# A change to a kernel

A Trainium2 kernel in Tile. Each change is traced through the code before it is run; then its result is given, and at the end why.

## The inputs

From the reference program:

~~~python
D_MODEL = 1024
BATCH = 1
SEQ = 512
DEPTH = 2
CTX_LEN = 256
GRID_W = 64
Q_BLOCK = 128
ROPE_THETA = 10000.0
EPS = 1e-6
F_GROUPS = 4
F_GROUP_DIM = 128
F_WIDTH = F_GROUPS * F_GROUP_DIM
MLA_HEADS = 8
MLA_Q_RANK = 256
MLA_KV_RANK = 256
MLA_NOPE_DIM = 64
MLA_ROPE_DIM = 32
MLA_QK_DIM = MLA_NOPE_DIM + MLA_ROPE_DIM
MLA_V_DIM = 64
MLA_WIDTH = MLA_HEADS * MLA_V_DIM
GQA_HEADS = 8
GQA_KV_HEADS = 2
GQA_GROUP = GQA_HEADS // GQA_KV_HEADS
GQA_HEAD_DIM = 64
GQA_WIDTH = GQA_HEADS * GQA_HEAD_DIM
GQA_KV_WIDTH = GQA_KV_HEADS * GQA_HEAD_DIM
N_BRANCHES = 3
D_FF = 4 * D_MODEL
N_MOD = 6
KV_COLS = MLA_KV_RANK + MLA_ROPE_DIM + 2 * GQA_KV_WIDTH
KV_SPLITS = (MLA_KV_RANK, MLA_KV_RANK + MLA_ROPE_DIM, MLA_KV_RANK + MLA_ROPE_DIM + GQA_KV_WIDTH)
REST_SPLITS = (F_WIDTH, F_WIDTH + MLA_Q_RANK, F_WIDTH + MLA_Q_RANK + GQA_WIDTH)
IN_COLS = KV_COLS + F_WIDTH + MLA_Q_RANK + GQA_WIDTH + N_BRANCHES * D_MODEL
kernel_name = "hybrid_fourier_mla_gqa_dit_prefix"
def setup_inputs(seed: int = 0) -> dict:
    key = jax.random.key(seed)
    ks = iter(jax.random.split(key, 32))
    def nrm(shape, scale):
        return jax.random.normal(next(ks), shape, jnp.float32) * scale
    def gain(shape):
        return 1.0 + nrm(shape, 0.02)
    L, D = DEPTH, D_MODEL
    beta = (8.0 * DEPTH) ** -0.25
    return {
        "x": nrm((BATCH, SEQ, D), 1.0),
        "c": nrm((BATCH, D), 1.0),
        "ctx": nrm((BATCH, CTX_LEN, D), 1.0),
        "c_ctx": nrm((D,), 1.0),
        "w_ada": nrm((L, D, N_MOD * D), 0.5 * D ** -0.5),
        "b_ada": nrm((L, N_MOD * D), 0.01),
        "w_in": nrm((L, D, IN_COLS), D ** -0.5),
        "b_gate": nrm((L, N_BRANCHES * D), 0.01),
        "mla_q_g": gain((L, MLA_Q_RANK)),
        "mla_kv_g": gain((L, MLA_KV_RANK)),
        "w_uq": nrm((L, MLA_Q_RANK, MLA_HEADS * MLA_QK_DIM), MLA_Q_RANK ** -0.5),
        "w_uk": nrm((L, MLA_KV_RANK, MLA_HEADS * MLA_NOPE_DIM), MLA_KV_RANK ** -0.5),
        "w_uv": nrm((L, MLA_KV_RANK, MLA_HEADS * MLA_V_DIM), MLA_KV_RANK ** -0.5),
        "gqa_q_g": gain((L, GQA_HEAD_DIM)),
        "gqa_k_g": gain((L, GQA_HEAD_DIM)),
        "w_fo": nrm((L, F_WIDTH, D), F_WIDTH ** -0.5),
        "w_mo": nrm((L, MLA_WIDTH, D), MLA_WIDTH ** -0.5),
        "w_go": nrm((L, GQA_WIDTH, D), GQA_WIDTH ** -0.5),
        "w_o": nrm((L, D, D), beta * D ** -0.5),
        "ln1_g": gain((L, D)),
        "ln1_b": nrm((L, D), 0.02),
        "w1": nrm((L, D, D_FF), D ** -0.5),
        "w2": nrm((L, D_FF, D), beta * D_FF ** -0.5),
        "ln2_g": gain((L, D)),
        "ln2_b": nrm((L, D), 0.02),
    }
def setup_inputs(seed=0):
    import zlib
    import numpy as np
    out = dict(_drawn_inputs(seed))
    spreads = {}
    factors = {'ctx': 8.0,
     'c_ctx': 5.103,
     'b_ada': 6.855,
     'b_gate': 8.0,
     'mla_q_g': 8.0,
     'mla_kv_g': 8.0,
     'w_uq': 8.0,
     'w_uk': 8.0,
     'w_uv': 2.696,
     'gqa_q_g': 8.0,
     'gqa_k_g': 8.0,
     'w_go': 2.734}
    for name, (base, spread) in spreads.items():
        noise = np.random.default_rng([zlib.crc32(name.encode()), seed]).standard_normal(out[name].shape)
        drawn = base * np.exp(spread * noise) if base else spread * noise
        out[name] = __import__('jax').numpy.asarray(drawn.astype(out[name].dtype))
    for name, factor in factors.items():
        out[name] = (out[name] * factor).astype(out[name].dtype)
    return out
~~~

## The kernel

This version passes the check below. Parts that the changes do not touch are left out, as marked.

~~~python
import itertools
import math
from contextlib import ExitStack
import numpy as np
import concourse.bass as bass
import concourse.tile as tile
from concourse import mybir
F32 = mybir.dt.float32
F32R = mybir.dt.float32r
AF = mybir.ActivationFunctionType
ALU = mybir.AluOpType
AXX = mybir.AxisListType.X
# ... lines 13 to 15 left out
D = 1024
SEQ = 512
# ... lines 18 to 25 left out
OFF_F, OFF_CQ, OFF_QG, OFF_GATE = 544, 1056, 1312, 1824
NGRP = 8
def shape_tables():
# ... lines 29 to 34 left out
    rows = np.repeat(np.arange(SEQ // 64), 64).astype(np.float32)
# ... lines 36 to 74 left out
class Act:
    def __init__(self, *parts):
        self.parts = [p if isinstance(p, list) else [(0, p.shape[1], p)] for p in parts]
    def at(self, part, k, sl=slice(None)):
        for k0, k1, t in self.parts[part]:
            if k0 <= k < k1:
                return t[:, k - k0, sl]
    def cols(self, part, sl):
        return [(k0, k1, t[:, :, sl]) for k0, k1, t in self.parts[part]]
class Build:
    def __init__(self, tc, A):
        self.tc, self.nc, self.A = tc, tc.nc, A
        self.es = ExitStack()
# ... lines 88 to 90 left out
    def pool(self, es, name, bufs=1, space=None, side=None):
        kw = {}
        if space is not None:
            kw["space"] = space
        if side is not None:
            kw["side"] = side
        if space is not DRAM:
            kw["reuse_waits"] = "tile"
        return es.enter_context(self.tc.tile_pool(name=name, bufs=bufs, **kw))
    def t(self, pool, shape, tag, dt=F32, bufs=None):
        self.n += 1
        kw = {} if bufs is None else {"bufs": bufs}
        return pool.tile(list(shape), dt, tag=tag, name=f"{tag}_{self.n}", **kw)
    def raw(self, pieces, shape):
        r = self.t(self.wp, shape, "raw", bufs=3)
        for sl, v in pieces:
            self.nc.sync.dma_start(r[sl], v)
        return r
    def split(self, src, shape):
        nc = self.nc
        hi = self.t(self.wp, shape, "wh", F32R, bufs=self.NW)
        lo = self.t(self.wp, shape, "wl", F32R, bufs=self.NW)
        nc.scalar.copy(hi, src)
        nc.vector.tensor_sub(lo, src, hi.bitcast(F32))
        return hi, lo
    def split_to(self, hi, lo, src):
        self.nc.scalar.copy(hi, src)
        self.nc.vector.tensor_sub(lo, src, hi.bitcast(F32))
    def chain(self, out, terms):
        n = len(terms)
        for i, (l, r) in enumerate(terms):
            self.nc.tensor.matmul(out, l, r, start=(i == 0), stop=(i == n - 1))
    def bank(self):
        return self.t(self.ps, [128, 512], "one", bufs=4)
    def two(self):
        return self.t(self.ps, [128, 2, 512], "two", bufs=2)
    def w(self, name, l):
        return self.A[name][l].rearrange("(k p) n -> p k n", p=128)
    def unitsA(self, view, c0, nchunk, K=8):
        for g in range(0, nchunk, 2):
            us = [tuple(self.t(self.wp, [128, K, 128], x, F32R, bufs=self.NW) for x in ("wh", "wl")) for _ in range(2)]
            for q in range(2):
                ks = slice(q * K // 2, (q + 1) * K // 2)
                r = self.raw([(slice(None), view[:, ks, c0 + g * 128:c0 + (g + 2) * 128])], [128, K // 2, 256])
                for u in range(2):
# ... lines 136 to 141 stand in the diff
        out = []
        for g in range(0, nk, kper):
            n = min(kper, nk - g)
            pieces = []
            c = 0
            for a, b in colpieces:
                pieces.append(((slice(None), slice(None), slice(c, c + b - a)), view[:, k0 + g:k0 + g + n, a:b]))
                c += b - a
            r = self.raw(pieces, [128, n, ncol])
            hi, lo = self.split(r, [128, n, ncol])
            out += [(hi[:, k], lo[:, k]) for k in range(n)]
        return out
    def termsA(self, unit, act, sl=slice(None), K=8):
        hi, lo = unit
        ts = []
        for k in range(K):
            ts += [(hi[:, k, :], act.at(0, k, sl)), (hi[:, k, :], act.at(1, k, sl)), (lo[:, k, :], act.at(0, k, sl))]
        return ts
    def termsB(self, lh, units, cols=slice(None)):
        ts = []
        for k, (hi, lo) in enumerate(units):
            a, b = lh(k)
            ts += [(a, hi[:, cols]), (a, lo[:, cols]), (b, hi[:, cols])]
        return ts
    def rstd(self, ms, n):
# ... lines 167 to 179 stand in the diff
        return mv[:, 0:1], rs
    def neg_mean(self, mu, rs):
        nb = self.t(self.sm, [128, 1], "nb", bufs=2)
        self.nc.vector.scalar_tensor_tensor(nb, mu, -1.0, rs, op0=ALU.mult, op1=ALU.mult)
        return nb
    def modulate(self, x, pool, cols, act, sl, quick):
        nc = self.nc
        mu, rs = self.ln_stats(x)
        nb = self.neg_mean(mu, rs)
        yield
        xn = self.t(pool, [128, D], "xn", bufs=2)
        nc.scalar.activation(xn, x, AF.Identity, bias=nb, scale=rs)
        yield
        ps = self.two()
# ... lines 194 to 196 left out
        for j in range(8):
            src = ps[:, j // 4, (j % 4) * 128:(j % 4 + 1) * 128]
            if quick and j % 2:
                nc.vector.tensor_scalar(h[:, j], src, cols[:, 0, j:j + 1], cols[:, 1, j:j + 1], op0=ALU.mult, op1=ALU.add)
            else:
                nc.scalar.activation(h[:, j], src, AF.Identity, bias=cols[:, 1, j:j + 1], scale=cols[:, 0, j:j + 1])
        yield
        for (k0, k1, hi), (_, _, lo) in zip(act.cols(0, sl), act.cols(1, sl)):
            if quick and k1 - k0 == 8:
                for a in (0, 4):
                    nc.scalar.copy(hi[:, a:a + 4], h[:, a:a + 4])
                    nc.vector.tensor_sub(lo[:, a:a + 4], h[:, a:a + 4], hi[:, a:a + 4].bitcast(F32))
# ... lines 209 to 215 stand in the diff
            if i < n:
                live.append(start(i))
                i += 1
# ... lines 219 to 224 stand in the diff
        nc.sync.dma_start(cc[:, 0, :], A["c"][0].rearrange("(k p) -> p k", p=128))
        nc.scalar.dma_start(cc[:, 1, :], A["c_ctx"].rearrange("(k p) -> p k", p=128))
        th = self.t(self.sm, [128, 2, 8], "th", bufs=1)
        nc.scalar.activation(th, cc, AF.Tanh, scale=0.5)
        s = self.t(self.sm, [128, 2, 8], "silu", bufs=1)
        nc.vector.scalar_tensor_tensor(s, th, 1.0, cc, op0=ALU.add, op1=ALU.mult)
        nc.vector.tensor_scalar_mul(s, s, 0.5)
        self.s = s
    def mod_start(self, pool):
        nc, A = self.nc, self.A
        view = self.w("w_ada", 0)
        ws = {}
        for g in range(4):
            for q in (0, 3, 1, 2):
                w = ws[q, g] = self.t(pool, [128, 2, 512], "ada", bufs=8)
                nc.sync.dma_start(w, view[:, 2 * g:2 * g + 2, q * 512:(q + 1) * 512])
        acc = [self.t(pool, [128, 512], f"macc{s}", bufs=1) for s in range(2)]
        bc = self.t(pool, [128, 16], "bc")
        nc.scalar.dma_start(bc, A["b_ada"][0, 0:2048].rearrange("(k p) -> p k", p=128))
        ps = [self.bank() for _ in range(3)]
        for g in range(4):
            for q in (0, 3, 1, 2):
                w = ws[q, g]
                for e in range(2):
# ... lines 249 to 252 left out
                    for s in range(2):
                        sc = self.s[:, s, k:k + 1]
                        if k == 0:
                            nc.vector.tensor_scalar_mul(acc[s], w[:, e, :], sc)
                        else:
                            nc.vector.scalar_tensor_tensor(acc[s], w[:, e, :], sc, acc[s], op0=ALU.mult, op1=ALU.add)
        pc = self.bank()
# ... lines 260 to 265 left out
        for s in range(2):
            for j in range(4):
                nc.tensor.matmul(cols[:, s, 12 + j:13 + j], acc[s][:, j * 128:(j + 1) * 128], self.onef, start=True, stop=True)
        for s in range(2):
            dst = self.mc[0][0][s]
            nc.vector.tensor_add(dst[:, 1, :], cols[:, s, 0:8], bc[:, 0:8])
            nc.vector.scalar_tensor_tensor(dst[:, 0, :], cols[:, s, 8:16], 1.0, bc[:, 8:16], op0=ALU.add, op1=ALU.add)
    def mod_chunk(self, l, q, streams, pool):
# ... lines 274 to 281 stand in the diff
                for s in range(streams):
                    sc = self.s[:, s, 2 * g + k:2 * g + k + 1]
                    if g == 0 and k == 0:
                        nc.vector.tensor_scalar_mul(acc[s], r[:, k, :], sc)
                    else:
# ... lines 287 to 297 stand in the diff
    def mod_chunks(self, l, qs, pool):
        for q, streams in qs:
            yield from self.mod_chunk(l, q, streams, pool)
    def load_cols(self, l, sub, s):
        nc = self.nc
        o = 3 * sub * D
        dst = self.mc[l][sub][s]
        m = self.mods[l][s]
        nc.sync.dma_start(dst[:, 1, :], m[o:o + D].rearrange("(k p) -> p k", p=128))
        nc.sync.dma_start(dst[:, 0, :], m[o + D:o + 2 * D].rearrange("(k p) -> p k", p=128))
        nc.vector.tensor_scalar_add(dst[:, 0, :], dst[:, 0, :], 1.0)
    def cfg(self, l):
        self.l = l
        if l == 0:
            self.T, self.NB, self.NH, self.NT = TALL, 384, 2, 6
        else:
            self.T, self.NB, self.NH, self.NT = SEQ, 512, 1, 4
        self.TPH = self.NB // 128
    def block(self, shape, dt=F32R, small=False):
        return self.t(self.hbB if small else self.hbA, shape, "hbB" if small else "hbA", dt)
    def where(self, i):
        h, o = divmod(i, self.TPH)
        return h, slice(o * 128, (o + 1) * 128)
    def halves(self):
        return [(h, slice(h * self.NB, (h + 1) * self.NB)) for h in range(self.NH)]
    def tile_list(self):
        return list(range(self.NT)) + ([4, 5] if self.l else [])
    def xrow(self, l, i):
# ... lines 326 to 332 stand in the diff
            fp = self.pool(es, f"f{l}", side="right")
            cd = self.t(fp, [128, 2, 256], "cd", F32R)
            cs = self.t(fp, [128, 2, 2, 4, 258], "cs", F32R)
            if l == 0:
                cc = self.t(fp, [128, 2, 2, 2, 256], "cc", F32R)
            def tables():
                r = self.raw([(slice(None), A["dft_d"])], [128, 256])
                self.split_to(cd[:, 0], cd[:, 1], r)
                for x in range(2):
                    for v in range(2):
                        r = self.raw([(slice(None), A["dft_s"][:, x, 2 * v:2 * v + 2])], [128, 2, 258])
                        self.split_to(cs[:, 0, x, 2 * v:2 * v + 2], cs[:, 1, x, 2 * v:2 * v + 2], r)
                if l == 0:
                    r = self.raw([(slice(None), A["dft_c"])], [128, 2, 2, 256])
                    self.split_to(cc[:, 0], cc[:, 1], r)
            def group(g):
# ... lines 349 to 356 stand in the diff
                yield
                ab = self.block([128, 2, NT, 256], small=True)
                for i in range(0, NT, 2):
                    ps = self.bank().rearrange("p (a b) -> p a b", a=2)
                    for e in range(2):
                        s = slice((i + e) * 128, (i + e + 1) * 128)
                        self.chain(ps[:, e, :], [(u[:, 0, s], cd[:, 0]), (u[:, 0, s], cd[:, 1]), (u[:, 1, s], cd[:, 0])])
                    self.split_to(ab[:, 0, i:i + 2, :], ab[:, 1, i:i + 2, :], ps)
                yield
                pa, pb = self.bank(), self.bank()
                for v, p in ((1, pb), (0, pa)):
# ... lines 368 to 371 left out
                    self.chain(p[:, :258], ts)
# ... lines 373 to 377 left out
                if l == 0:
                    p = self.bank()
# ... lines 380 to 384 left out
                    self.chain(p[:, :256], ts)
                    nc.scalar.copy(f[:, 512:768], p[:, :256])
                nc.sync.dma_start(self.oT[l][0][g], f)
            self.skew(4, group, newest=True)
    def small_proj(self, l, hT, es_mla, es_gqa):
        nc, A = self.nc, self.A
        T, NT = self.T, self.NT
        mp = self.pool(es_mla, f"mla{l}", side="right")
        gp = self.pool(es_gqa, f"gqa{l}", side="right")
# ... lines 394 to 398 left out
        QG = [self.block([128, 8, 384] if l == 0 else [128, 4, 512], small=True) for _ in range(2)]
        self.qgv = (lambda h, i: QG[i // 3][:, h, (i % 3) * 128:(i % 3 + 1) * 128]) if l == 0 else (lambda h, i: QG[h // 4][:, h % 4, i * 128:(i + 1) * 128])
        view = self.w("w_in", l)
        with ExitStack() as es:
            tp = self.pool(es, f"sp{l}")
            def rope_tables(nm, scale):
                rt = self.raw([(slice(None), A["rope_g"])], [128, 2, 6, 64])
                tab = self.t(tp, [128, 2, 6, 64], "tab")
                gr = self.t(tp, [128, 64], "gr", bufs=1)
                nc.sync.dma_start(gr, A[nm][l].partition_broadcast(128))
                if scale != 1.0:
                    nc.vector.tensor_scalar_mul(gr, gr, scale)
                gb = lambda a, b: gr[:, a:b].unsqueeze(1).to_broadcast([128, 6, b - a])
                nc.vector.tensor_tensor(tab[:, 0], rt[:, 0], gb(0, 64), op=ALU.mult)
                nc.vector.tensor_tensor(tab[:, 1, :, 0:32], rt[:, 1, :, 0:32], gb(32, 64), op=ALU.mult)
                nc.vector.tensor_tensor(tab[:, 1, :, 32:64], rt[:, 1, :, 32:64], gb(0, 32), op=ALU.mult)
# ... lines 415 to 509 left out
            def queries(g):
                def f(units, tab, i):
                    ps = proj(units, i, 256)
                    psv = ps[:, :256].rearrange("p (h d) -> p h d", h=4)
                    sq = self.t(tp, [128, 4, 64], "qb", bufs=1)
# ... lines 515 to 542 left out
            ):
                if tabs:
                    tab = rope_tables(*tabs)
                units = self.unitsB(view, 0, 8, cols)
                for i in tiles:
                    nxt = f(units, tab if f is not ckv else None, i)
# ... lines 549 to 554 left out
    def gates(self, l, hT, tp):
        nc, A = self.nc, self.A
# ... lines 557 to 569 left out
        for j, unit, h, sl in order():
# ... lines 571 to 577 left out
        for _ in mods:
# ... lines 579 to 586 left out
        for _ in a:
            pass
    def score_steps(self, hd):
        nc = self.nc
        qf, kf, rs, col = hd["qf"], hd["kf"], hd["rs"], hd["col"]
# ... lines 592 to 610 left out
    def value_steps(self, hd):
        nc = self.nc
        vf, dst = hd["vf"], hd["dst"]
        st = {}
# ... lines 615 to 617 left out
                nc.tensor.transpose(pt[:, i * 128:(i + 1) * 128], hd["ex"][:, i, tt * 128:(tt + 1) * 128], self.ident)
# ... lines 619 to 650 left out
        T = [lambda t=t: tr(t) for t in range(6)]
# ... lines 652 to 656 left out
    def branch_out(self, l, pool, b):
        nc = self.nc
        NB = self.NB
        view = self.w("w_go" if b else "w_fo", l)
        def rows(sl):
# ... lines 662 to 673 left out
        nxt = weights(0)
        store = lambda: None
        for h, sl in self.halves():
            o = rows(sl)
            for j in range(8):
# ... lines 679 to 685 left out
                for k in range(4):
                    for n, (p, q) in enumerate(((0, 0), (0, 1), (1, 0))):
                        nc.tensor.matmul(ps[:, :NB], w[:, p, k], o[:, k, q], start=(k == 0 and n == 0), stop=(k == 3 and n == 2))
                    if k == 1 and (j < 7 or h < self.NH - 1):
                        nxt = weights((j + 1) % 8)
# ... lines 691 to 706 left out
    def run_heads(self, heads, fill, then=None):
# ... lines 708 to 711 left out
        for n in range(len(heads) + 1):
# ... lines 713 to 715 left out
            T, V = self.value_steps(prev) if prev else ([], [])
            T, V, S = T[::-1], V[::-1], S[::-1]
            pop = lambda q: q.pop()() if q else None
# ... lines 719 to 736 left out
    def normalise(self, l, branch, grp, rs, pairs):
        nc = self.nc
        NT, T = self.NT, self.T
# ... lines 740 to 761 left out
    def gqa_heads(self, l):
        NT = self.NT
# ... lines 764 to 776 left out
    def head(self, l, branch, grp, g, qf, kf, vf, prep):
        if g == 0:
            self.grp_state = {"rs": self.t(self.sm, [128, self.NT, 4], "rsum", bufs=2), "pairs": [None, None]}
        st = self.grp_state
# ... lines 781 to 787 left out
    def mla_weights(self, l):
        nc, A = self.nc, self.A
# ... lines 790 to 794 left out
        def weights(p):
            raw = self.t(self.wp, [128, 2, 3, 128], "raw", bufs=3)
# ... lines 797 to 804 left out
    def mla(self, l, ap, fill):
        nc, A = self.nc, self.A
        T, NT, NB = self.T, self.NT, self.NB
        with ExitStack() as es:
            xp = self.pool(es, f"mx{l}", side="right")
            tq = self.t(xp, [128, 2, T], "tq")
            nc.sync.dma_start(tq, A["tq"][:, :, :T])
            kb = [self.t(xp, [128, 2, TALL], f"kb{e}", F32R) for e in range(2)]
            for e in range(2):
                r = slice(64, 128) if e == 0 else slice(0, 64)
                nc.vector.tensor_copy(kb[e][r], self.kr4[r].bitcast(F32))
            V = [self.block([128, 6, 4, 2, 64], small=(l == 1 and g == 1)) for g in range(2)]
            uv, ws, weights = self.uvw
            uv = [(uv[0][:, k], uv[1][:, k]) for k in range(2)]
            for tt in range(6):
                s = slice(tt * 128, (tt + 1) * 128)
                ps = self.bank()
                self.chain(ps, self.termsB(lambda k: (self.ckvT[:, k, 0, s], self.ckvT[:, k, 1, s]), uv))
                for g in range(2):
                    src = ps[:, g * 256:(g + 1) * 256].rearrange("p (h d) -> p h d", h=4)
                    self.split_to(V[g][:, tt, :, 0, :], V[g][:, tt, :, 1, :], src)
            heads = []
            qbs = {}
            def prep(h):
                e = h % 2
                wh, wl = ws[h // 2]
                if e == 0:
                    qbs[h // 2] = self.block([128, 2, 2, T], small=True)
                    for th in range(2):
                        s = slice(th * 384, (th + 1) * 384)
                        ps = self.bank()
# ... lines 836 to 838 left out
                        self.chain(ps[:, :384], ts)
                        for f in range(2):
                            r = slice(f * 64, (f + 1) * 64)
                            self.split_to(kb[f][r, 0, s], kb[f][r, 1, s], ps[r, :384])
                qb = qbs[h // 2]
                for hf, s in self.halves():
                    ps = self.bank()
# ... lines 846 to 848 left out
                    self.chain(ps[:, :NB], ts)
                    qs = self.t(ap, [128, NB], "ot", bufs=2)
                    nc.vector.tensor_tensor(qs, ps[:, :NB], tq[:, e, s], op=ALU.mult)
                    self.split_to(qb[:, e, 0, s], qb[:, e, 1, s], qs)
                if e == 1 and h < 7:
                    weights(h // 2 + 1)
            for h in range(8):
                e = h % 2
                def qf(i, h=h, e=e):
                    s = slice(i * 128, (i + 1) * 128)
                    qb = qbs[h // 2]
                    return [qb[:, e, 0, s], qb[:, e, 0, s], qb[:, e, 1, s]]
                def kf(sl, e=e):
                    return [kb[e][:, 0, sl], kb[e][:, 1, sl], kb[e][:, 0, sl]]
                def vf(tt, h=h):
                    return V[h // 4][:, tt, h % 4].rearrange("p a b -> p (a b)")
                heads.append(self.head(l, 1, h // 4, h % 4, qf, kf, vf, lambda h=h: prep(h)))
            self.run_heads(heads, fill)
# ... lines 867 to 873 stand in the diff
            for jp in range(0, 8, 2):
                hi, lo = gen.next()
                for e in range(2):
                    c = slice(e * 128, (e + 1) * 128)
                    g = self.t(tp, [128, T], "g", bufs=6)
                    nc.sync.dma_start(g, self.gT[l][8 + jp + e])
                    y = self.t(tp, [128, T], "y", bufs=6)
                    nc.sync.dma_start(y, self.yG[l][jp + e])
                    for h, sl in self.halves():
                        ps = self.bank()
                        ts = []
                        for k in range(4):
                            oh, ol = (self.om[k // 2][:, k % 2, part, sl] for part in range(2))
                            ts += [(hi[:, k, c], oh), (hi[:, k, c], ol), (lo[:, k, c], oh)]
                        self.chain(ps[:, :NB], ts)
                        nc.vector.scalar_tensor_tensor(g[:, sl], g[:, sl], 1.0, ps[:, :NB], op0=ALU.add, op1=ALU.mult)
                        nc.vector.tensor_add(y[:, sl], y[:, sl], g[:, sl])
                        mh, ml = M[h].at(0, jp + e), M[h].at(1, jp + e)
                        nc.scalar.activation(mh, y[:, sl], AF.Copy, scale=0.5)
                        nc.vector.scalar_tensor_tensor(ml, y[:, sl], 0.5, mh.bitcast(F32), op0=ALU.mult, op1=ALU.subtract)
        return M
    def unitsM(self, name, l):
        b = self
        view = self.w(name, l)
        class G:
            j = 0
            def next(s):
                c = slice(s.j * 256, (s.j + 1) * 256)
                s.j += 1
                r = b.raw([(slice(None), view[:, :, c])], [128, 4, 256])
                return b.split(r, [128, 4, 256])
        return G()
    def affine_rows(self, pool, name, l):
# ... lines 907 to 915 stand in the diff
        yield
    def alloc_hT2(self):
        if self.l == 0:
            return Act(self.block([128, 8, self.NB]), self.block([128, 8, self.NB]))
        hi = [(k, k + 4, self.block([128, 4, self.NB], small=True)) for k in (0, 4)]
        lo = self.block([128, 8, self.NB])
        return Act(hi, [(0, 4, lo[:, 0:4]), (4, 8, lo[:, 4:8])])
    def out_proj(self, l, M, rp, lp):
        nc, A = self.nc, self.A
        NT = self.NT
# ... lines 926 to 932 stand in the diff
            gm = []
            for s in range(2 if l == 0 else 1):
                g = self.t(lp, [128, 512], f"gm{s}")
                nc.sync.dma_start(g, self.mods[l][s][2 * D + ch * 512:2 * D + (ch + 1) * 512].partition_broadcast(128))
                gm.append(g)
            def part(i):
                h, ts = self.where(i)
                xh = self.t(lp, [128, 512], "xh", bufs=2)
                nc.sync.dma_start(xh, self.xrow(l, i)[:, c])
                ps = self.bank()
                self.chain(ps, self.termsB(lambda k: (M[h].at(0, k, ts), M[h].at(1, k, ts)), units))
                r = rows[i]
                nc.vector.tensor_tensor(r[:, c], ps, gm[0 if i < 4 else 1], op=ALU.mult)
                nc.vector.scalar_tensor_tensor(r[:, c], xh, ALPHA, r[:, c], op0=ALU.mult, op1=ALU.add)
            def last(i):
# ... lines 948 to 954 stand in the diff
                    hT.append(self.alloc_hT2())
                yield from self.modulate(r, lp, self.mc[l][1][0 if i < 4 else 1], hT[h], ts, i == NT - 1)
# ... lines 957 to 966 stand in the diff
        v1, v2 = self.w("w1", l), self.w("w2", l)
        acc = [self.t(rp, [128, D], "r") for _ in range(NT)]
        es = ExitStack()
        up = self.pool(es, f"u{l}")
        mods = self.mod_chunks(1, [(q, 2 if q < 4 else 1) for q in range(12)], up) if l == 0 else iter(())
        gms = []
        def w2_terms(U, units, i, half):
            h, o = divmod(i, self.TPH)
            s = slice(o * 128, (o + 1) * 128)
            return self.termsB(lambda k: (U[h][:, k, 0, s], U[h][:, k, 1, s]), units[half])
        for g in range(NGRP):
            if g % 2 == 0:
# ... lines 979 to 1001 stand in the diff
                for ch in range(2):
                    c = slice(ch * 512, (ch + 1) * 512)
                    units = {ch: self.unitsB(v2, g * gcf, gcf, [(ch * 512, (ch + 1) * 512)])}
                    for i in range(NT):
                        ps = self.bank()
                        self.chain(ps, w2_terms(U, units, i, ch))
                        if i % 3 == 2:
                            next(mods, None)
                        if g == 0:
                            nc.scalar.copy(acc[i][:, c], ps)
                        else:
                            nc.vector.tensor_add(acc[i][:, c], acc[i][:, c], ps)
            if g == NGRP - 3:
                for _ in mods:
                    pass
            if g == NGRP - 2:
                for i in range(NT):
                    if i in (0, 4):
# ... lines 1020 to 1032 stand in the diff
        g2, b2 = self.affine_rows(lp, "ln2_g", l), self.affine_rows(lp, "ln2_b", l)
        units = {ch: self.unitsB(v2, (NGRP - 1) * gcf, gcf, [(ch * 512, (ch + 1) * 512)]) for ch in range(2)}
        def tile(i):
            r = acc[i]
            for ch in range(2):
                c = slice(ch * 512, (ch + 1) * 512)
                ps = self.bank()
                self.chain(ps, w2_terms(U, units, i, ch))
                t = self.t(lp, [128, 512], "yg", bufs=2)
# ... lines 1042 to 1050 stand in the diff
        self.NW = 5
        self.KEEP = 8
        self.LATE = 3
        cp = self.pool(es, "const")
        self.sm = self.pool(es, "small")
        self.wp = self.pool(es, "w")
        self.ps = self.pool(es, "ps", space=PSUM)
        dp = self.pool(es, "dram", space=DRAM)
        self.ident = self.t(cp, [128, 128], "ident")
        nc.scalar.dma_start(self.ident, A["ident"])
# ... lines 1061 to 1073 left out
        self.mods = [[dt([6 * D], f"md{l}{s}") for s in range(2)] for l in range(2)]
        T = [TALL, SEQ]
# ... lines 1076 to 1079 left out
        self.x1 = [[dt([128, D], f"x1{l}{i}") for i in range(T[l] // 128)] for l in range(2)]
        self.xs = [dt([128, D], f"xs{i}") for i in range(4)]
        hb_es = ExitStack()
# ... lines 1083 to 1085 left out
        hT = [Act(self.block([128, 8, 384]), self.block([128, 8, 384])) for _ in range(2)]
        with ExitStack() as e2:
            lp = self.pool(e2, "p1", side="right")
            sf = self.t(lp, [4, 2, 128], "self")
            nc.scalar.dma_start(sf, A["sel"])
            nc.vector.tensor_copy(self.sel, sf)
            self.mod_start(lp)
            xT = [self.block([128, 8, 384], F32, small=True) for _ in range(2)]
            for i in range(6):
                x = self.t(lp, [128, D], "x", bufs=3)
                nc.scalar.dma_start(x, self.xrow(0, i))
                mu, rs = self.ln_stats(x)
                nb = self.neg_mean(mu, rs)
                nc.scalar.activation(x, x, AF.Identity, bias=nb, scale=rs)
# ... lines 1100 to 1103 left out
                nc.scalar.copy(xT[h][:, :, o * 128:(o + 1) * 128], ps.rearrange("p a (b c) -> p (a b) c", b=4))
            fgen = self.unitsA(self.w("w_in", 0), OFF_F, 4)
            first = [next(fgen), next(fgen)]
            for j in range(8):
                for h, segs in ((0, ((0, 384, 0),)), (1, ((0, 128, 0), (128, 384, 1)))):
                    for a, b, s in segs:
                        m = self.mc[0][0][s]
                        nc.gpsimd.tensor_scalar(xT[h][:, j, a:b], xT[h][:, j, a:b], m[:, 0, j:j + 1], m[:, 1, j:j + 1], op0=ALU.mult, op1=ALU.add)
# ... lines 1112 to 1118 stand in the diff
                nt = len(self.tile_list())
                gates = self.gates(l, hT, gtp)
                self.interleave(self.small_proj(l, hT, em, eg), 3 * nt + 2 * self.NT, gates, 24 * self.NH - self.LATE)
                heads = self.gqa_heads(l)
                first_scores = heads[0]["scores"] = self.score_steps(heads[0])
                for _ in range(4):
                    first_scores.pop(0)()
                    next(gates, None)
                for _ in gates:
                    pass
            with ExitStack() as ea:
                ap = self.ap = self.pool(ea, f"at{l}")
                steps, calls = 32 * self.NH, 9 * (7 if l == 0 else 6)
                fill = self.branch_out(l, ap, 0)
                self.run_heads(heads, self.paced(fill, steps, calls), lambda: self.mla_weights(l))
                eg.close()
                fill = itertools.chain(fill, self.branch_out(l, ap, 2))
                self.mla(l, ap, self.paced(fill, steps - self.KEEP, calls))
                for _ in fill:
                    pass
            em.close()
            M = self.merge(l)
            if l == 0:
                for s in range(2):
# ... lines 1143 to 1155 stand in the diff
                for s in range(2):
                    self.load_cols(1, 0, s)
                nxt = {}
                def after(i, r):
                    if i < 4:
                        nc.sync.dma_start(self.xs[i], r)
                    if not nxt:
                        hb_es.close()
                        self.hbA = self.pool(hb_es, "hbA1", bufs=3)
                        nxt["h"] = [Act(self.block([128, 8, 512]), self.block([128, 8, 512]))]
                        c = self.block([128, 2, 8, 256])
                        self.hTc = Act(c[:, 0], c[:, 1])
                    act, j = (nxt["h"][0], i) if i < 4 else (self.hTc, i - 4)
                    yield from self.modulate(r, lp, self.mc[1][0][0 if i < 4 else 1], act, slice(j * 128, (j + 1) * 128), i == 5)
            else:
# ... lines 1171 to 1181 stand in the diff
        "gqa_q_g", "gqa_k_g", "w_fo", "w_mo", "w_go", "w_o", "ln1_g", "ln1_b", "w1", "w2", "ln2_g", "ln2_b"]
def program(nc, arrays):
    A = {n: nc.dram_tensor(f"in_{n}_dram", a.shape, mybir.dt.from_np(a.dtype), kind="ExternalInput").ap() for n, a in arrays.items()}
    A["out"] = nc.dram_tensor("out_0_dram", (1, SEQ, D), F32, kind="ExternalOutput").ap()
    with tile.TileContext(nc) as tc:
        Build(tc, A).run()
def kernel(**inputs):
    import concourse.bacc as bacc
    from concourse.bass_utils import run_bass_kernel_spmd
# ... lines 1191 to 1196 left out
~~~

## The check

Each version is built for the chip and then run in the instruction-level simulator with its race detector on. The run must end, and the outputs must be finite and agree with the reference within bounds. A version can fail by a data race, a semaphore race, a deadlock, NaN or inf, wrong values, a read of memory that it has not written, or a refusal by the build. The simulator fills memory that was never written with NaN and refuses most reads of bytes that still belong to an earlier tile. Tile gives a tile its slot at its first write; tiles of one tag take their slots in the order in which the code first writes them, while other ready work may be reordered; a deadlock over slots is found when the kernel is built.

## Change 1, to the kernel above

~~~diff
--- before.py
+++ after.py
@@ -136,6 +136,14 @@
                     self.split_to(us[u][0][:, ks], us[u][1][:, ks], r[:, :, u * 128:(u + 1) * 128])
             yield us[0]
             yield us[1]
+    def ahead(self, view, c0, n):
+        out = []
+        for u in range(n):
+            r = self.raw([(slice(None), view[:, :, c0 + u * 128:c0 + (u + 1) * 128])], [128, 8, 128])
+            hi, lo = (self.t(self.wx, [128, 8, 128], x, F32R, bufs=self.NX) for x in ("xh", "xl"))
+            self.split_to(hi, lo, r)
+            out.append((hi, lo))
+        return out
     def unitsB(self, view, k0, nk, colpieces):
         ncol = sum(b - a for a, b in colpieces)
         kper = min(1024 // ncol, nk)
@@ -167,13 +175,17 @@
         nc = self.nc
         nc.gpsimd.tensor_scalar_add(ms, ms, EPS)
         nc.gpsimd.tensor_tensor(ms, ms, self.mhalf[:, :n], op=ALU.pow)
-    def ln_stats(self, x):
+    def half_stats(self, x, st, i):
+        self.nc.vector.bn_stats(st[:, i], x[:, i * 512:(i + 1) * 512])
+    def ln_stats(self, x, st=None):
         nc = self.nc
-        st = self.t(self.sm, [128, 2, 6], "st", bufs=2)
+        known = st is not None
+        if not known:
+            st = self.t(self.sm, [128, 2, 6], "st", bufs=2)
         mv = self.t(self.sm, [128, 2], "mv", bufs=3)
         rs = self.t(self.sm, [128, 1], "rs", bufs=3)
-        for i in range(2):
-            nc.vector.bn_stats(st[:, i], x[:, i * 512:(i + 1) * 512])
+        for i in range(known, 2):
+            self.half_stats(x, st, i)
         nc.vector.bn_aggr(mv, st)
         nc.vector.tensor_scalar_add(rs, mv[:, 1:2], EPS)
         nc.gpsimd.tensor_tensor(rs, rs, self.mhalf[:, 0:1], op=ALU.pow)
@@ -209,7 +221,7 @@
             else:
                 nc.scalar.copy(hi, h[:, k0:k1])
                 (nc.vector if quick else nc.gpsimd).tensor_tensor(lo, h[:, k0:k1], hi.bitcast(F32), op=ALU.subtract)
-    def skew(self, n, start, newest=False):
+    def skew(self, n, start, newest=False, fill=iter(())):
         live = []
         i = 0
         while i < n or live:
@@ -219,6 +231,8 @@
             for g in live[::-1] if newest else list(live):
                 if next(g, self) is self:
                     live.remove(g)
+            if i == n:
+                next(fill, None)
     def silu(self):
         nc, A = self.nc, self.A
         cc = self.t(self.sm, [128, 2, 8], "cc", bufs=1)
@@ -274,8 +288,6 @@
         nc, A = self.nc, self.A
         view = self.w("w_ada", l)
         acc = [self.t(pool, [128, 512], f"macc{s}", bufs=1) for s in range(streams)]
-        b = self.t(pool, [1, 512], "mb", bufs=1)
-        nc.sync.dma_start(b, A["b_ada"][l, q * 512:(q + 1) * 512].unsqueeze(0))
         for g in range(4):
             r = self.raw([(slice(None), view[:, 2 * g:2 * g + 2, q * 512:(q + 1) * 512])], [128, 2, 512])
             for k in range(2):
@@ -287,11 +299,12 @@
                         nc.vector.scalar_tensor_tensor(acc[s], r[:, k, :], sc, acc[s], op0=ALU.mult, op1=ALU.add)
             yield
         hl = [self.split(acc[s], [128, 512]) for s in range(streams)]
+        b = self.raw([(slice(None), A["b_ada"][l, q * 512:(q + 1) * 512].unsqueeze(0))], [1, 512])
         yield
         for s in range(streams):
             ps = self.bank()
             self.chain(ps[:1, :], [(self.one[:, 0:1], x) for x in hl[s]])
-            r = self.t(pool, [1, 512], "mrow", bufs=1)
+            r = acc[s][0:1, :]
             nc.vector.tensor_add(r, ps[:1, :], b)
             nc.sync.dma_start(self.mods[l][s][q * 512:(q + 1) * 512].unsqueeze(0), r)
         yield
@@ -326,7 +339,7 @@
         if l == 0:
             return self.A["x"][0, i * 128:(i + 1) * 128, :] if i < 4 else self.A["ctx"][0, (i - 4) * 128:(i - 3) * 128, :]
         return self.xs[i]
-    def fourier(self, l, hT, units):
+    def fourier(self, l, hT, units, pre):
         nc, A = self.nc, self.A
         T, NT = self.T, self.NT
         with ExitStack() as es:
@@ -349,8 +362,11 @@
                 unit = next(units)
                 u = self.t(fp, [128, 2, T], "u", F32R, bufs=2)
                 for h, sl in self.halves():
-                    ps = self.bank()
-                    self.chain(ps[:, :self.NB], self.termsA(unit, hT[h]))
+                    if g < len(pre):
+                        ps = pre[g]
+                    else:
+                        ps = self.bank()
+                        self.chain(ps[:, :self.NB], self.termsA(unit, hT[h]))
                     self.split_to(u[:, 0, sl], u[:, 1, sl], ps[:, :self.NB])
                 if g == 0:
                     tables()
@@ -867,7 +883,7 @@
     def merge(self, l):
         nc, A = self.nc, self.A
         T, NB = self.T, self.NB
-        M = [Act(*[self.block([128, 8, NB], small=(l == 0 and h == 0)) for _ in range(2)]) for h in range(self.NH)]
+        M = [Act(*[self.block([128, 8, NB], small=(l == 0 and h == 1)) for _ in range(2)]) for h in range(self.NH)]
         with ExitStack() as es:
             tp = self.pool(es, f"mt{l}", side="right")
             gen = self.unitsM("w_mo", l)
@@ -907,9 +923,9 @@
         r = self.t(pool, [128, D], name)
         self.nc.sync.dma_start(r, self.A[name][l].partition_broadcast(128))
         return r
-    def ln_affine(self, x, g, b):
+    def ln_affine(self, x, g, b, st):
         nc = self.nc
-        mu, rs = self.ln_stats(x)
+        mu, rs = self.ln_stats(x, st)
         nc.vector.scalar_tensor_tensor(x, x, mu, g, op0=ALU.subtract, op1=ALU.mult)
         yield
         nc.vector.scalar_tensor_tensor(x, x, rs, b, op0=ALU.mult, op1=ALU.add)
@@ -926,7 +942,17 @@
         g1, b1 = self.affine_rows(lp, "ln1_g", l), self.affine_rows(lp, "ln1_b", l)
         view = self.w("w_o", l)
         rows = [self.t(rp, [128, D], "r") for _ in range(NT)]
+        sts = [self.t(self.sm, [128, 2, 6], "str", bufs=6) for _ in range(NT)]
         hT = []
+        v1 = self.w("w1", l)
+        n = self.NB if self.NH == 2 else 256
+        pre = []
+        def start():
+            for unit in self.early:
+                ps = self.bank()
+                self.chain(ps[:, :n], self.termsA(unit, hT[0], slice(0, n)))
+                pre.append(ps)
+                yield
         for ch in range(2):
             c = slice(ch * 512, (ch + 1) * 512)
             units = self.unitsB(view, 0, 8, [(ch * 512, (ch + 1) * 512)])
@@ -948,7 +974,7 @@
                 part(i)
                 yield
                 r = rows[i]
-                yield from self.ln_affine(r, g1, b1)
+                yield from self.ln_affine(r, g1, b1, sts[i])
                 nc.sync.dma_start(self.x1[l][i], r)
                 h, ts = self.where(i)
                 if ts.start == 0:
@@ -957,10 +983,12 @@
             if ch == 0:
                 for i in range(NT):
                     part(i)
+                    self.half_stats(rows[i], sts[i], 0)
+                self.early = self.ahead(v1, 0, self.NX)
             else:
-                self.skew(NT, last)
-        return hT
-    def mlp(self, l, hT, rp, lq):
+                self.skew(NT, last, fill=start())
+        return hT, pre
+    def mlp(self, l, hT, pre, rp, lq):
         nc, A = self.nc, self.A
         NT, NB, T = self.NT, self.NB, self.T
         gcf = DFF // NGRP // 128
@@ -979,23 +1007,25 @@
                 U = [self.t(up, [128, gcf, 2, NB], "u", F32R, bufs=self.NH) for _ in range(self.NH)]
             else:
                 U = [self.block([128, gcf, 2, NB], small=(l == 0)) for _ in range(self.NH)]
-            def w1(j, unit, h, n0, n):
-                ps = self.bank()
-                self.chain(ps[:, :n], self.termsA(unit, hT[h], slice(n0, n0 + n)))
+            def w1(j, unit, h, n0, n, ps=None):
+                if ps is None:
+                    ps = self.bank()
+                    self.chain(ps[:, :n], self.termsA(unit, hT[h], slice(n0, n0 + n)))
                 a = self.t(up, [128, NB], "relu", bufs=2)
                 nc.scalar.activation(a[:, :n], ps[:, :n], AF.Relu)
-                q = self.t(up, [128, NB], "sq", bufs=2)
-                nc.vector.scalar_tensor_tensor(q[:, :n], ps[:, :n], 0.0, a[:, :n], op0=ALU.max, op1=ALU.mult)
-                self.split_to(U[h][:, j, 0, n0:n0 + n], U[h][:, j, 1, n0:n0 + n], q[:, :n])
+                nc.vector.scalar_tensor_tensor(a[:, :n], ps[:, :n], 0.0, a[:, :n], op0=ALU.max, op1=ALU.mult)
+                self.split_to(U[h][:, j, 0, n0:n0 + n], U[h][:, j, 1, n0:n0 + n], a[:, :n])
                 next(mods, None)
-            gen = self.unitsA(v1, g * gcf * 128, gcf)
             if g == 0:
-                us = list(gen)
+                us = self.early
                 for h, n0, n in [(h, 0, NB) for h in range(2)] if self.NH == 2 else [(0, 0, 256), (0, 256, 256)]:
                     for j, unit in enumerate(us):
-                        w1(j, unit, h, n0, n)
+                        w1(j, unit, h, n0, n, pre.pop(0) if pre else None)
+                for j, unit in enumerate(self.unitsA(v1, len(us) * 128, gcf - len(us)), len(us)):
+                    for h in range(self.NH):
+                        w1(j, unit, h, 0, NB)
             else:
-                for j, unit in enumerate(gen):
+                for j, unit in enumerate(self.unitsA(v1, g * gcf * 128, gcf)):
                     for h in range(self.NH):
                         w1(j, unit, h, 0, NB)
             if g < NGRP - 1:
@@ -1020,13 +1050,12 @@
                         gm = self.t(lq, [128, D], "gm", bufs=1 if l else 2)
                         nc.sync.dma_start(gm, self.mods[l][0 if i < 4 else 1][5 * D:6 * D].partition_broadcast(128))
                         gms.append(gm)
-                    x1 = self.t(lq, [128, D], "x1", bufs=1)
-                    nc.sync.dma_start(x1, self.x1[l][i])
+                    x1 = self.raw([(slice(None), self.x1[l][i])], [128, D])
                     nc.gpsimd.tensor_tensor(acc[i], acc[i], gms[-1], op=ALU.mult)
                     nc.vector.scalar_tensor_tensor(acc[i], x1, ALPHA, acc[i], op0=ALU.mult, op1=ALU.add)
         es.close()
         return acc, U, w2_terms, gcf, gms
-    def mlp_end(self, l, acc, U, w2_terms, gcf, gms, lp, after):
+    def mlp_end(self, l, acc, U, w2_terms, gcf, gms, lp, after, fill):
         nc, A = self.nc, self.A
         NT = self.NT
         v2 = self.w("w2", l)
@@ -1042,9 +1071,9 @@
                 nc.vector.tensor_tensor(t, ps, gms[0 if i < 4 else 1][:, c], op=ALU.mult)
                 nc.gpsimd.tensor_tensor(r[:, c], r[:, c], t, op=ALU.add)
             yield
-            yield from self.ln_affine(r, g2, b2)
+            yield from self.ln_affine(r, g2, b2, None)
             yield from after(i, r)
-        self.skew(NT, tile)
+        self.skew(NT, tile, fill=fill)
     def run(self):
         tc, nc, A = self.tc, self.nc, self.A
         es = self.es
@@ -1112,7 +1141,11 @@
                     self.split_to(hT[h].at(0, j), hT[h].at(1, j), xT[h][:, j, :])
         for l in range(DEPTH):
             self.cfg(l)
-            self.fourier(l, hT, itertools.chain(first, fgen) if l == 0 else self.unitsA(self.w("w_in", l), OFF_F, 4))
+            if l == 0:
+                self.fourier(l, hT, itertools.chain(first, fgen), [])
+            else:
+                self.fourier(l, hT, itertools.chain(self.early, self.unitsA(self.w("w_in", l), OFF_F + 256, 2)), pre)
+                exf.close()
             em, eg = ExitStack(), ExitStack()
             with ExitStack() as e2:
                 gtp = self.pool(e2, f"gt{l}")
@@ -1143,13 +1176,16 @@
                     self.load_cols(0, 1, s)
             else:
                 self.load_cols(1, 1, 0)
+            self.NX = 2 if l == 0 else 4
+            ex = ExitStack()
+            self.wx = self.pool(ex, f"wx{l}", side="right")
             er = ExitStack()
             rp = self.pool(er, f"rows{l}", bufs=self.NT, side="right")
             with ExitStack() as e2:
                 lp = self.pool(e2, f"op{l}", side="right")
-                hT = self.out_proj(l, M, rp, lp)
+                hT, pre = self.out_proj(l, M, rp, lp)
             lq = self.pool(er, f"lq{l}", side="right")
-            acc, U, w2t, gcf, gms = self.mlp(l, hT, rp, lq)
+            acc, U, w2t, gcf, gms = self.mlp(l, hT, pre, rp, lq)
             e2 = ExitStack()
             lp = self.pool(e2, f"le{l}", side="right")
             if l == 0:
@@ -1171,11 +1207,25 @@
                 def after(i, r):
                     nc.sync.dma_start(A["out"][0, i * 128:(i + 1) * 128, :], r)
                     yield
-            self.mlp_end(l, acc, U, w2t, gcf, gms, lp, after)
+            pre = []
+            def begin():
+                ps = [self.bank() for _ in self.early]
+                for s in (slice(0, 256), slice(256, 512)):
+                    for unit, p in zip(self.early, ps):
+                        self.chain(p[:, s], self.termsA(unit, nxt["h"][0], s))
+                        yield
+                pre.extend(ps)
+            if l == 0:
+                self.early = self.ahead(self.w("w_in", 1), OFF_F, 2)
+            self.mlp_end(l, acc, U, w2t, gcf, gms, lp, after, begin() if l == 0 else iter(()))
             if l == 0:
                 hT = nxt["h"]
             e2.close()
             er.close()
+            if l == 0:
+                exf = ex
+            else:
+                ex.close()
         hb_es.close()
         es.close()
 _INS = ["x", "c", "ctx", "c_ctx", "w_ada", "b_ada", "w_in", "b_gate", "mla_q_g", "mla_kv_g", "w_uq", "w_uk", "w_uv",
~~~

### Trace

1. Hunks in order.
- `ahead`: new loads through "raw" into tags "xh"/"xl" of `self.wx`, `bufs=self.NX`.
- `ln_stats`/`half_stats`: optional prefilled `st`.
- `skew`: new `fill`, advanced by `if i == n: next(fill, None)`.
- `mod_chunk`: bias moves to a "raw" tile; result row becomes `acc[s][0:1, :]`.
- `fourier`: takes `pre` PSUM tiles for its first groups.
- `merge`: small/large pools of M swap halves.
- `ln_affine`: takes `st`.
- `out_proj`: six "str" tiles, `start()` matmuls into "one" banks, returns `pre`.
- `mlp`: consumes `self.early` and `pre`; "sq" folds into "relu"; x1 goes to "raw".
- `mlp_end`: `fill` passed to `skew`.
- `run`: pools `wx{l}`, generator `begin`, `exf`.

2. `half_stats`. Does every "str" tile get both halves before `bn_aggr`? In the ch == 0 pass, `self.half_stats(rows[i], sts[i], 0)` follows `part(i)`, which writes `r[:, 0:512]`. In `last`, `part(i)` writes columns 512 to 1023, then `range(known, 2)` is `range(1, 2)` and fills index 1. With six tiles (l = 0) or four (l = 1) against `bufs=6`, layer 1 reuses slots whose readers ended in layer 0. Both halves are present.

3. `mod_chunk`. Row `r = acc[s][0:1, :]` overwrites partition 0 of an accumulator that `self.split(acc[s], ...)` read earlier; Tile tracks that write after read. `b` is a [1, 512] "raw" tile, written by DMA before `tensor_add`. The next chunk's write of `macc` waits on the row's DMA read. Operands are PSUM plus SBUF, one PSUM input, which VectorE takes. It closes.

4. "relu" in place: `a = max(ps, 0) * a`, same access pattern in and out, written by ScalarE and then VectorE with a tracked dependency. The values equal the former "sq". The Trainium skill's overlap caution concerns partial overlap of a single source in a two-port mode; here the overlap is exact and one input is in PSUM. It closes.

5. PSUM slots. Tag "one" has 4 banks. For l = 0, `pre` holds 2. For l = 1, NX = 4 and `pre` holds all 4, but `fill` is first advanced once `i == n`, after the inner loop in which the last tile runs `part`; later stages take only `two()`. In `mlp`, `pre.pop(0)` is used for the first four `w1` calls, which drain the banks before the fifth asks for one. At l = 0, `begin` holds 2 banks, also after the last tile's chain. No slot cycle shows here.

6. `skew` timing. The loop is `while i < n or live:`; each trip starts one tile while `i < n` and advances every live generator once, and then the new line runs. Question: when `fill` runs, have the columns it reads been written by earlier code?
The steps of `last(i)`, one per `next`:
- next 1: `part(i)`, yield.
- next 2: `ln_stats` and the first `scalar_tensor_tensor`, yield inside `ln_affine`.
- next 3: second `scalar_tensor_tensor`, yield.
- next 4: DMA to `self.x1`, `hT.append(self.alloc_hT2())` where `ts.start == 0`, `modulate`'s statistics, yield.
- next 5: `xn`, yield.
- next 6: transposes and the `h[:, j]` writes, yield.
- next 7: `nc.scalar.copy(hi...)` and the subtraction into `lo`, then the end.
So tile i writes its columns of `hT` on trip i + 6, counting trips from 0. Lines 194 to 196 are left out, but a yield there could only delay this.

7. Layer 0, n = 6. Variable `i` reaches 6 on trip 5, so `fill` first advances at the end of trip 5. `start()` takes the first unit and calls `self.chain(ps[:, :n], self.termsA(unit, hT[0], slice(0, n)))` with n = NB = 384. `hT[0]` exists, since tile 0 appended it on trip 3. Its columns 0:128 are written on trip 6, 128:256 on trip 7 and 256:384 on trip 8. On trip 5 tile 0 has had six advances and stands at the yield just before its copies. All 24 matmuls of that chain are therefore emitted before any write of that `Act`. The second unit is emitted at the end of trip 6, when only columns 0:128 have been written.

8. Does a line close this? Tile derives dependencies from emission order: a read emitted ahead of a write is ordered before it, as a write after read, and not after it. `alloc_hT2` only calls `self.block`, which issues no memset or copy. `act.at` returns plain slices. `start()` has no initial yield or test on `len(live)`, and `skew` tests only `i == n`. Nothing delays the read, so it stays open.

9. Layer 1, n = 4: `i` is 4 on trip 3, `fill` advances on trips 3, 4, 5 and 6, while tile 0 writes on trip 6 and tile 1, whose columns belong to 0:256, on trip 7. The same order. `begin` at the end of layer 0 has it as well: the `tile` generator of `mlp_end` has one yield, two of `ln_affine` and then `modulate`, so `nxt["h"][0]` is created on trip 3 and first written on trip 6, while `begin` reads its columns 0:256 at the end of trip 5.

10. Remaining places. In `fourier` for l = 1, NH = 1 and `pre` holds two full 512-column banks, matched with groups 0 and 1; `next(units)` consumes the two early units and then `OFF_F + 256`. Indices agree. In `mlp` for l = 0, `us` has 2 units for h = 0, taking `pre`, and h = 1 computes its own; the following units start at `len(us) * 128`. Indices agree. `merge` swaps which half uses the small pool; the pool depths are on left-out lines, so nothing is concluded.

11. Weighing. The fault of step 7 occurs on every schedule, at the first `out_proj`, because emission order fixes it. The matmul reads a tile that has no write yet, thus no slot holding its data. The forecast is a read of memory never written, with a NaN or a build refusal as lesser alternatives for how that same read shows itself.

Verdict before the run: it reads memory that it has not written, or goes out of bounds (chance of passing: 5 in 100).

### Result

The version read memory that it had not written, or went out of bounds.

~~~text
RuntimeError: Attempt to read data for sbuf tensor hbA_1595_8557 (id: 1075) accessed memory that's potentially conflicting with
  - hbA_1302_7009 (line 103, 
~~~

## Trying a fix

Step 7's read fits the message: hbA_1595_8557, the tensor being read, is likely an `hT[0]` block without a write, and hbA_1302_7009 an earlier "hbA" tile; the text is cut. Steps 9's two sites share it. One gate in `skew` covers all; a drain completes `begin`.

~~~diff
--- before.py
+++ after.py
@@ -232,6 +232,8 @@
                 if next(g, self) is self:
                     live.remove(g)
-            if i == n:
+            if i == n and len(live) <= 2:
                 next(fill, None)
+        for _ in fill:
+            pass
     def silu(self):
         nc, A = self.nc, self.A
~~~

With at most two tiles live, six-tile loops have finished tiles 0 to 3 and the four-tile loop tiles 0 and 1, which covers 384, 512 and 256 columns. The drain lets `begin` reach `pre.extend(ps)`, since only three trips remain for its five advances. At layer 1 it fills all four banks, but `mlp` pops them before asking for another. The main risk is a second fault in pool slots or tile order that the early read hid. Chance of passing: 85 in 100.

The patched version passed the check.

The run confirms that the three early reads are gone; the patched version was not run on a chip. The patch cures the fault but orders more than needed: in layer 0 `start()` could begin on trip 8 and `begin` on trip 7, while both now wait for trip 9. In `begin`, and in layer 1's `start()`, the fourth chain falls to the drain, after the last trip of the loop. The new bank load and the `merge` swap passed, but no run tested them alone.

## Why change 1 failed

Tile's derived dependencies order a read after a write only if the code emits the write first. `i == n` says that the last tile has been started; what the filler needs is that the tiles whose columns it reads have emitted their writes of those columns. Before the change, `skew` had no `fill`, and the matmuls on `hT` were emitted in `mlp` and `fourier`, after the whole loop. That the simulator refuses such a read comes from the check and the message. By the code a chip would multiply stale bytes too (not run).

The trace in hindsight. The forecast was right. Step 7 decided it, on the trip count of step 6, and both hold on a recount. The result settles the doubt in step 8: nothing delayed the read, and the bytes still belonged to another `hbA` tile. Step 9's two further early reads, `start()` in layer 1 and `begin`, are not in the patched version, where the test on `len(live)` holds both back. Step 6 rested in part on the left-out lines of `modulate`; the gate does not, since a tile leaves `live` only when its generator has ended. Step 10 left the pool depths of `merge` open; the message does not touch them, and the patched version passed with the swap in place.

To carry over. When filler work is issued from a round-robin of generators, count the trip on which each tile it reads is written, and compare it with the trip on which the filler reads it, for every range of columns it reads.
